# A change to a kernel

A Trainium2 kernel in Tile. Each change is traced through the code before it is run; then its result is given, and at the end why.

## The inputs

From the reference program:

~~~python
D_MODEL = 1024
BATCH = 1
SEQ = 2048
DEPTH = 1
D_DN = 512
DN_HEADS = 4
DN_HEAD_DIM = 128
CONV_WIDTH = 4
CHUNK = 64
D_ATT = 512
ATT_HEADS = 8
ATT_HEAD_DIM = 64
DILATED_PATTERNS = ((128, 1), (512, 4), (2048, 16))
N_BUCKETS = 32
MAX_DISTANCE = 2048
D_MIX = D_DN + D_ATT
D_IN = 4 * D_DN + 2 * DN_HEADS + 4 * D_ATT
EPS = 1e-6
kernel_name = "hybrid_deltanet_dilated_attention_layer"
_drawn_inputs = setup_inputs
def setup_inputs(seed: int = 0) -> dict:
    key = jax.random.key(seed)
    ks = jax.random.split(key, 11)
    x = jax.random.normal(ks[0], (BATCH, SEQ, D_MODEL), jnp.float32)
    norm_w = 1.0 + 0.1 * jax.random.normal(ks[1], (DEPTH, D_MODEL), jnp.float32)
    w_in = jax.random.normal(ks[2], (DEPTH, D_MODEL, D_IN), jnp.float32) * (D_MODEL ** -0.5)
    conv_w = jax.random.normal(ks[3], (DEPTH, CONV_WIDTH, 3 * D_DN), jnp.float32) * (CONV_WIDTH ** -0.5)
    a_log = jnp.log(jax.random.uniform(ks[4], (DEPTH, DN_HEADS), jnp.float32, minval=1.0, maxval=16.0))
    dt = jnp.exp(jax.random.uniform(ks[5], (DEPTH, DN_HEADS), jnp.float32,
                                    minval=math.log(1e-3), maxval=math.log(1e-1)))
    dt_bias = dt + jnp.log(-jnp.expm1(-dt))
    dn_norm_w = 1.0 + 0.1 * jax.random.normal(ks[6], (DEPTH, DN_HEAD_DIM), jnp.float32)
    q_norm_w = 1.0 + 0.1 * jax.random.normal(ks[7], (DEPTH, ATT_HEAD_DIM), jnp.float32)
    k_norm_w = 1.0 + 0.1 * jax.random.normal(ks[8], (DEPTH, ATT_HEAD_DIM), jnp.float32)
    rel_bias = 0.5 * jax.random.normal(ks[9], (ATT_HEADS, N_BUCKETS), jnp.float32)
    w_out = jax.random.normal(ks[10], (DEPTH, D_MIX, D_MODEL), jnp.float32) * (D_MIX ** -0.5)
    return {"x": x, "norm_w": norm_w, "w_in": w_in, "conv_w": conv_w, "a_log": a_log,
            "dt_bias": dt_bias, "dn_norm_w": dn_norm_w, "q_norm_w": q_norm_w,
            "k_norm_w": k_norm_w, "rel_bias": rel_bias, "w_out": w_out}
def setup_inputs(seed=0):
    import zlib
    import numpy as np
    out = dict(_drawn_inputs(seed))
    spreads = {}
    factors = {'q_norm_w': 8.0, 'k_norm_w': 8.0}
    for name, (base, spread) in spreads.items():
        noise = np.random.default_rng([zlib.crc32(name.encode()), seed]).standard_normal(out[name].shape)
        drawn = base * np.exp(spread * noise) if base else spread * noise
        out[name] = __import__('jax').numpy.asarray(drawn.astype(out[name].dtype))
    for name, factor in factors.items():
        out[name] = (out[name] * factor).astype(out[name].dtype)
    return out
~~~

## The kernel

This version passes the check below.

~~~python
import math
from contextlib import ExitStack
import numpy as np
import concourse.bass as bass
import concourse.tile as tile
from concourse import mybir
F32 = mybir.dt.float32
F32R = mybir.dt.float32r
AF = mybir.ActivationFunctionType
ALU = mybir.AluOpType
AX = mybir.AxisListType
PSUM = bass.MemoryType.PSUM
DRAM = bass.MemoryType.DRAM
P = 128
S = 2048
D = 1024
KT = 8
NT = 16
EPS = 1e-6
NEG = -1.0e30
CH = 64
PR1A = (400000, 420000)
PE1A = 300000
PRINV = (440000, 760000)
PGATE = 1900000
PRPREP = 1200000
PROUT = 1000000
PJB = 2
QB, POB, FBB, PRB = 2, 1, 2, 3
CPE = ((0, 1, 0), (1, 0, 1))
EVE = (0, 0, 0)
PATT0 = 2400000
PSPLIT = 1950000
PATTERNS = ((128, 1), (512, 4), (2048, 16))
N_BUCKETS = 32
MAX_DISTANCE = 2048
def make_consts():
    i = np.arange(P)
    same = (i[:, None] // CH) == (i[None, :] // CH)
    ident = np.eye(P)
    tri = same & (i[:, None] <= i[None, :])
    strict = same & (i[:, None] > i[None, :])
    even = np.repeat((i < CH)[:, None], P, 1)
    odd = ~even
    j = (i % CH)[:, None]
    q = np.arange(CH)[None, :]
    mneg = np.where(q >= j, 0.0, NEG)
    id64 = (q == j)
    return np.concatenate([np.asarray(a, np.float32) for a in (ident, mneg, id64, tri, strict, even, odd)], 1)
def t5_bucket(dist):
    max_exact = N_BUCKETS // 2
    d = np.maximum(dist, 1).astype(np.float64)
    large = max_exact + (np.log(d / max_exact) / math.log(MAX_DISTANCE / max_exact)
                         * (N_BUCKETS - max_exact)).astype(np.int32)
    large = np.minimum(large, N_BUCKETS - 1)
    return np.where(dist < max_exact, dist, large).astype(np.int32)
def make_onehot():
    oh = np.zeros((N_BUCKETS + 1, 3, 256), np.float32)
    step = 191 - np.arange(256)
    ok = (step >= 0) & (step <= 128)
    for p, (_, r) in enumerate(PATTERNS):
        b = t5_bucket(np.clip(step, 0, 128) * r)
        oh[b[ok], p, np.nonzero(ok)[0]] = 1.0
        oh[N_BUCKETS, p, ~ok] = NEG
    return oh.reshape(N_BUCKETS + 1, 768)
def dap(t, off, dims):
    return bass.AP(tensor=t.tensor, offset=t.offset + off, ap=[list(d) for d in dims])
def hybrid(tc, xT, x, norm_w, w_in, conv_w, a_log, dt_bias, dn_norm_w, q_norm_w, k_norm_w,
           rel_bias, w_out, consts, onehot, out):
    nc = tc.nc
    opened = []
    def pool(name, bufs=1, side="left", space=None):
        g = tc.tile_pool(name=name, bufs=bufs, side=side, space=space) if space is not None else \
            tc.tile_pool(name=name, bufs=bufs, side=side)
        p = g.__enter__()
        opened.append(g)
        return p, g
    def close(g):
        opened.remove(g)
        g.__exit__(None, None, None)
    dma = nc.sync.dma_start
    dr, _ = pool("dr", space=DRAM)
    qkvT_d = [[dr.tile([P, 32, 2, CH], F32, name=f"cv{w}{p}") for p in range(2)] for w in range(3)]
    zs_d = dr.tile([S, 512], F32, name="zs_d")
    gate_d = [dr.tile([P, S], F32, name=f"gate{p}") for p in range(4)]
    rows_d = dr.tile([4, 4, S], F32, name="rows_d")
    rstd_d = dr.tile([1, S], F32, name="rstd_d")
    A_d = [dr.tile([2, 16, P, CH], F32, name=f"A{i}") for i in range(2)]
    Es_d = [dr.tile([2, 16, P, CH], F32, name=f"Es{i}") for i in range(2)]
    D0_d = [dr.tile([64, 32, 32], F32, name=f"D0{i}") for i in range(2)]
    qkT_d = [[dr.tile([P, S], F32, name=f"qk{w}{p}") for p in range(4)] for w in range(2)]
    v_d = dr.tile([S, 512], F32, name="v_d")
    y_d = dr.tile([S, 512], F32, name="y_d")
    bs_d = dr.tile([8, 3, 64 * 256], F32, name="bs_d")
    ml_d = [[dr.tile([2, 96, CH], F32, name=f"ml{h}{p}") for p in range(4)] for h in range(2)]
    F_d = [[dr.tile([3, 2, 1024], F32, name=f"F{h}{p}") for p in range(4)] for h in range(2)]
    mx_d = dr.tile([4, P, S], F32, name="mx_d")
    acc_d = dr.tile([S, D], F32, name="acc_d")
    cst, _ = pool("cst")
    cs = cst.tile([P, P + 2 * CH], F32, name="cs")
    ident, mneg, id64 = cs[:, :P], cs[:, P:P + CH], cs[:, P + CH:P + 2 * CH]
    nw = cst.tile([P, KT], F32, name="nw")
    cw = cst.tile([P, 12, 4], F32, name="cw")
    rstd = cst.tile([P, NT], F32, name="rstd")
    mhalf = cst.tile([P, 4], F32, name="mhalf")
    nc.vector.memset(mhalf, -0.5)
    phalf = cst.tile([P, 4], F32, name="phalf")
    nc.vector.memset(phalf, 0.5)
    ba = cst.tile([P, 8, NT], F32, name="ba")
    egl = [cst.tile([P, 64], F32, name=f"egl{i}") for i in range(2)]
    gc_u = cst.tile([P, 64], F32, name="gc_u")
    negc_u = cst.tile([P, 64], F32, name="negc_u")
    etl_u = cst.tile([P, 64], F32, name="etl_u")
    beta_u = cst.tile([P, 64], F32, name="beta_u")
    qw = cst.tile([P, 2], F32, name="qw")
    rs2 = cst.tile([P, NT], F32, name="rs2")
    ssqk = cst.tile([P, 64], F32, name="ssqk")
    sA_u = cst.tile([P, 64], F32, name="sA_u")
    ssqq = cst.tile([P, 64], F32, name="ssqq")
    ssqo = cst.tile([P, 64], F32, name="ssqo")
    xp0, xp0_g = pool("xp0", side="right")
    xp1, xp1_g = pool("xp1", side="left")
    xh, xl = {}, {}
    def alloc_x(tb, p_):
        xh[tb] = p_.tile([P, KT, 512], F32R, name=f"xh{tb % 2}")
        xl[tb] = p_.tile([P, KT, 512], F32R, name=f"xl{tb % 2}")
    for tb in range(4):
        alloc_x(tb, xp0 if tb < 2 else xp1)
    wp, wp_g = pool("wp", side="right")
    psA, psA_g = pool("psA", side="right", space=PSUM)
    def load_w(c0, n, eng, alt=None):
        ws = []
        for hf in range(2):
            raw = wp.tile([P, 4, 260], F32, name="wraw", bufs=2)
            dma(raw[:, :, :n], dap(w_in, hf * 512 * 4104 + c0, [[4104, P], [128 * 4104, 4], [1, n]]))
            if alt is not None and hf:
                wh = alt.tile([P, 4, 260], F32R, name="whz")
                wl = alt.tile([P, 4, 260], F32R, name="wlz")
            else:
                wh = wp.tile([P, 4, 260], F32R, name="wh", bufs=3)
                wl = wp.tile([P, 4, 260], F32R, name="wl", bufs=3)
            nc.scalar.activation(wh[:, :, :n], raw[:, :, :n], AF.Copy)
            eng.tensor_tensor(wl[:, :, :n], raw[:, :, :n], wh[:, :, :n].bitcast(F32), op=ALU.subtract)
            ws += [(wh, wl, k) for k in range(4)]
        return ws
    def proj_tok(ps, ws, tt, n):
        tb, o = divmod(tt, 4)
        for kt in range(KT):
            wh, wl, k = ws[kt]
            sh = xh[tb][:, kt, o * P:(o + 1) * P]
            sl = xl[tb][:, kt, o * P:(o + 1) * P]
            nc.tensor.matmul(ps[:, :n], sh, wh[:, k, :n], start=kt == 0, stop=False)
            nc.tensor.matmul(ps[:, :n], sh, wl[:, k, :n], start=False, stop=False)
            nc.tensor.matmul(ps[:, :n], sl, wh[:, k, :n], start=False, stop=kt == KT - 1)
    def proj_ch(ps, ws, c, tb):
        for kt in range(KT):
            wh, wl, k = ws[kt]
            nc.tensor.matmul(ps, wh[:, k, c * P:(c + 1) * P], xh[tb][:, kt, :], start=kt == 0, stop=False)
            nc.tensor.matmul(ps, wh[:, k, c * P:(c + 1) * P], xl[tb][:, kt, :], start=False, stop=False)
            nc.tensor.matmul(ps, wl[:, k, c * P:(c + 1) * P], xh[tb][:, kt, :], start=False, stop=kt == KT - 1)
    sp0, sp0_g = pool("sp0")
    dma(nw, norm_w)
    dnw_b = sp0.tile([P, P], F32, name="dnw_b")
    wz = [load_w(1536, 260, nc.vector), load_w(1796, 260, nc.vector, sp0)]
    nw_b = nw[:, :, None].to_broadcast([P, KT, P])
    def split_x(tt, p_, bufs):
        tb, o = divmod(tt, 4)
        xr = p_.tile([P, 1024], F32, name="big", bufs=bufs).rearrange("p (k c) -> p k c", k=KT)
        dma(xr, dap(xT, tt * P, [[S, P], [128 * S, KT], [1, P]]))
        nc.vector.tensor_tensor(xr, xr, nw_b, op=ALU.mult)
        hs = xh[tb][:, :, o * P:(o + 1) * P]
        nc.scalar.activation(hs, xr, AF.Copy)
        nc.vector.tensor_tensor(xl[tb][:, :, o * P:(o + 1) * P], xr, hs.bitcast(F32), op=ALU.subtract)
    for tt in range(NT):
        split_x(tt, sp0, 2)
        xn = sp0.tile([P, D], F32, name="xn", bufs=2)
        dma(xn, x[tt * P:(tt + 1) * P, :])
        ssq = sp0.tile([P, 1], F32, name="ssq", bufs=2)
        nc.scalar.activation(xn, xn, AF.Square, accum_out=ssq)
        nc.vector.tensor_scalar(ssq, ssq, 1.0 / D, EPS, op0=ALU.mult, op1=ALU.add)
        nc.gpsimd.tensor_tensor(rstd[:, tt:tt + 1], ssq, mhalf[:, :1], op=ALU.pow)
        zt = sp0.tile([P, 512], F32, name="zt", bufs=2)
        for b in range(2):
            ps = psA.tile([P, 512], F32, name="pj", bufs=PJB)
            proj_tok(ps, wz[b], tt, 260)
            n = 260 if b == 0 else 252
            if tt == 0 and b == 0:
                dma(dnw_b, dap(dn_norm_w, 0, [[0, P], [1, P]]))
                dma(cw, conv_w)
                dma(cs, consts[:, :P + 2 * CH])
                for w, src in enumerate((q_norm_w, k_norm_w)):
                    for s_ in range(2):
                        dma(qw[s_ * CH:(s_ + 1) * CH, w:w + 1], dap(src, 0, [[1, CH], [1, 1]]))
                nc.vector.tensor_scalar(qw[:, 0:1], qw[:, 0:1], 0.125, None, op0=ALU.mult)
            nc.scalar.activation(zt[:, b * 260:b * 260 + n], ps[:, :n], AF.Silu, scale=rstd[:, tt:tt + 1])
            if b:
                nc.vector.tensor_scalar(ba[:, :, tt], ps[:, 252:260], rstd[:, tt:tt + 1], None, op0=ALU.mult)
        nc.gpsimd.tensor_tensor(zt.rearrange("p (h d) -> p h d", h=4), zt.rearrange("p (h d) -> p h d", h=4),
                                dnw_b[:, None, :].to_broadcast([P, 4, P]), op=ALU.mult)
        dma(zs_d[tt * P:(tt + 1) * P, :], zt)
    rb = sp0.tile([N_BUCKETS + 1, 8], F32, name="rb")
    nc.vector.memset(rb, 1.0)
    dma(rb[:N_BUCKETS, :], rel_bias)
    oh = sp0.tile([N_BUCKETS + 1, 768], F32, name="oh")
    dma(oh, onehot)
    bv = sp0.tile([8, 3, 256], F32, name="bv")
    for i in range(2):
        pb = psA.tile([P, 512], F32, name="pm", bufs=1)
        n = 512 - 256 * i
        nc.tensor.matmul(pb[:8, :n], rb, oh[:, i * 512:i * 512 + n], start=True, stop=True)
        nc.vector.tensor_copy(bv.rearrange("p a b -> p (a b)")[:, i * 512:i * 512 + n], pb[:8, :n])
    for i in range(3):
        dma(dap(bs_d, i * 64 * 256, [[3 * 64 * 256, 8], [256, 64], [1, 256]]),
            bv[:, i, None, :].to_broadcast([8, 64, 256]))
    pr = psA.tile([P, 512], F32, name="pm", bufs=1)
    nc.tensor.transpose(pr[:NT, :P], rstd, ident)
    rr = sp0.tile([NT, P], F32, name="rr")
    nc.vector.tensor_copy(rr, pr[:NT, :P])
    dma(dap(rstd_d, 0, [[P, NT], [1, P]]), rr)
    close(sp0_g)
    spc, spc_g = pool("spc")
    rstd_b = spc.tile([P, S], F32, name="rstd_b")
    dma(rstd_b, dap(rstd_d, 0, [[0, P], [1, S]]))
    sp1, sp1_g = pool("sp1")
    msk = sp1.tile([P, 4, P], F32, name="msk")
    dma(msk.rearrange("p a b -> p (a b)"), consts[:, P + 2 * CH:])
    def small(name):
        return sp1.tile([P, 64], F32, name=name)
    bt = ba[:, 0:4, :].rearrange("p h t -> p (h t)")
    at = ba[:, 4:8, :]
    be = small("be")
    nc.scalar.activation(be, bt, AF.Exp, scale=-1.0)
    nc.vector.tensor_scalar(be, be, 1.0, None, op0=ALU.add)
    nc.vector.reciprocal(be, be)
    dtb = sp1.tile([P, 4], F32, name="dtb")
    dma(dtb, dap(dt_bias, 0, [[0, P], [1, 4]]))
    ea = sp1.tile([P, 4], F32, name="ea")
    dma(ea, dap(a_log, 0, [[0, P], [1, 4]]))
    nc.scalar.activation(ea, ea, AF.Exp)
    t_, mt, e_, d_, w_, w2, pl, g_ = (small(n) for n in ("t_", "mt", "e_", "d_", "w_", "w2", "pl", "g_"))
    nc.vector.tensor_tensor(t_.rearrange("p (h t) -> p h t", h=4), at, dtb[:, :, None].to_broadcast([P, 4, NT]),
                            op=ALU.add)
    nc.vector.scalar_tensor_tensor(mt, t_, -1.0, t_, op0=ALU.mult, op1=ALU.min)
    nc.scalar.activation(e_, mt, AF.Exp)
    nc.vector.tensor_scalar(d_, e_, 2.0, None, op0=ALU.add)
    nc.vector.reciprocal(d_, d_)
    nc.vector.tensor_tensor(w_, e_, d_, op=ALU.mult)
    nc.vector.tensor_tensor(w2, w_, w_, op=ALU.mult)
    nc.vector.tensor_scalar(pl, w2, 1.0 / 17, None, op0=ALU.mult)
    for k in (15, 13, 11, 9, 7, 5, 3):
        nc.vector.scalar_tensor_tensor(pl, pl, 1.0 / k, w2, op0=ALU.add, op1=ALU.mult)
    nc.vector.scalar_tensor_tensor(pl, pl, 1.0, w_, op0=ALU.add, op1=ALU.mult)
    nc.vector.tensor_scalar(t_, t_, 0.0, None, op0=ALU.max)
    nc.vector.scalar_tensor_tensor(g_, pl, 2.0, t_, op0=ALU.mult, op1=ALU.add)
    nc.vector.scalar_tensor_tensor(g_.rearrange("p (h t) -> p h t", h=4), g_.rearrange("p (h t) -> p h t", h=4), -1.0,
                                   ea[:, :, None].to_broadcast([P, 4, NT]), op0=ALU.mult, op1=ALU.mult)
    pg = psA.tile([P, 512], F32, name="pm", bufs=1)
    for k in range(4):
        nc.tensor.matmul(pg[:, k * 64:(k + 1) * 64], msk[:, k], g_, start=True, stop=True)
    gct = sp1.tile([P, 2, 64], F32, name="gct")
    nc.vector.tensor_copy(gct, pg[:, :P].rearrange("p (k c) -> p k c", k=2))
    for k in range(2):
        nc.scalar.activation(egl[k], pg[:, (2 + k) * 64:(3 + k) * 64], AF.Exp)
    pt_ = psA.tile([P, 512], F32, name="pm", bufs=1)
    for k, src in enumerate((gct[:, 0], gct[:, 1], be)):
        nc.tensor.transpose(pt_[:64, k * P:(k + 1) * P], src, ident)
    rw = sp1.tile([64, 4, P], F32, name="rw")
    nc.vector.tensor_copy(rw[:, 0:3].rearrange("p k c -> p (k c)"), pt_[:64, :3 * P])
    nc.scalar.activation(rw[:, 3], rw[:, 0], AF.Exp)
    dma(dap(rows_d, 0, [[P, 64], [4 * S, 4], [1, P]]), rw)
    ul = sp1.tile([64, 3, P], F32, name="ul")
    for pair in range(2):
        for k in range(3):
            dma(ul[pair * 32:(pair + 1) * 32, k].rearrange("p (s i) -> p s i", s=2),
                dap(rows_d, (k * 4 + 2 * pair) * S, [[CH, 32], [S, 2], [1, CH]]))
    pu = psA.tile([P, 512], F32, name="pm", bufs=1)
    for k in range(3):
        nc.tensor.transpose(pu[:, k * 64:(k + 1) * 64], ul[:, k], ident[:64, :64])
    nc.vector.tensor_copy(gc_u, pu[:, 0:64])
    nc.scalar.activation(negc_u, pu[:, 0:64], AF.Exp)
    nc.vector.tensor_scalar(negc_u, negc_u, -1.0, None, op0=ALU.mult)
    nc.scalar.activation(etl_u, pu[:, 64:128], AF.Exp)
    nc.vector.tensor_copy(beta_u, pu[:, 128:192])
    nc.vector.scalar_tensor_tensor(rs2, rstd, 1.0 / CH, rstd, op0=ALU.mult, op1=ALU.mult)
    close(sp1_g)
    mid, mid_g = pool("mid", side="right")
    def conv_proj(w, pair):
        ws = load_w(w * 512 + pair * 256, 256, nc.gpsimd)
        for c in range(2):
            ct = w * 4 + pair * 2 + c
            prev = None
            for tb in range(4):
                ps = psA.tile([P, 512], F32, name="pj", bufs=PJB)
                proj_ch(ps, ws, c, tb)
                u = spc.tile([P, 3 + 512], F32, name="cu", bufs=2)
                if tb == 0:
                    nc.vector.memset(u[:, :3], 0.0)
                else:
                    nc.vector.tensor_copy(u[:, :3], prev[:, 512:515])
                prev = u
                nc.vector.tensor_tensor(u[:, 3:], ps, rstd_b[:, tb * 512:(tb + 1) * 512], op=ALU.mult)
                y = spc.tile([P, 512], F32, name="cy", bufs=3)
                nc.scalar.mul(y, u[:, 0:512], cw[:, ct, 0:1])
                for i in range(1, 4):
                    nc.vector.scalar_tensor_tensor(y, u[:, i:i + 512], cw[:, ct, i:i + 1], y,
                                                   op0=ALU.mult, op1=ALU.add)
                nc.scalar.activation(y, y, AF.Silu)
                dma(qkvT_d[w][pair][:, tb * 8:(tb + 1) * 8, c, :], y.rearrange("p (c i) -> p c i", i=CH))
    def gate_proj(tbs, p_, rs):
        for g2 in range(2):
            ws = load_w(3592 + g2 * 256, 256, nc.gpsimd)
            for c in range(2):
                for i, tb in enumerate(tbs):
                    ps = psA.tile([P, 512], F32, name="pj", bufs=PJB)
                    proj_ch(ps, ws, c, tb)
                    y = p_.tile([P, 512], F32, name="cy", bufs=3)
                    nc.vector.tensor_tensor(y, ps, rs[:, i * 512:(i + 1) * 512], op=ALU.mult)
                    nc.scalar.activation(y, y, AF.Silu)
                    dma(gate_d[g2 * 2 + c][:, tb * 512:(tb + 1) * 512], y)
    for pair in range(2):
        conv_proj(1, pair)
    psD, psD_g = pool("psD", space=PSUM)
    def stage1a(pair, c0):
        hf, cc = divmod(c0, 16)
        u0 = pair * 32 + c0
        kT = mid.tile([P, 4, 2, CH], F32, name="kT1", bufs=1)
        dma(kT, qkvT_d[1][pair][:, c0:c0 + 4])
        gcr = mid.tile([P, 4 * CH], F32, name="t0", bufs=2)
        for s_ in range(2):
            dma(gcr[s_ * CH:(s_ + 1) * CH, :],
                dap(rows_d, (2 * pair + s_) * S + c0 * CH, [[0, CH], [1, 256]]))
        kk = psD.tile([P, 4, CH], F32, name="A", bufs=2)
        for u in range(4):
            for s_ in range(2):
                ks = kT[:, u, s_]
                nc.tensor.matmul(kk[s_ * CH:(s_ + 1) * CH, u, :], ks, ks, start=True, stop=True)
        pr0 = tc.cur_priority
        tc.cur_priority = pr0 + PE1A
        a4 = mid.tile([P, 4 * CH], F32, name="t1", bufs=2).rearrange("p (u i) -> p u i", u=4)
        E = mid.tile([P, 4 * CH], F32, name="t2", bufs=3).rearrange("p (u i) -> p u i", u=4)
        for u in range(4):
            nc.vector.tensor_tensor_reduce(out=a4[:, u], in0=kk[:, u], in1=id64, scale=1.0, scalar=0.0,
                                           op0=ALU.mult, op1=ALU.add, accum_out=ssqk[:, u0 + u:u0 + u + 1])
            nc.vector.scalar_tensor_tensor(E[:, u], gcr[:, u * CH:(u + 1) * CH], gc_u[:, u0 + u:u0 + u + 1], mneg,
                                           op0=ALU.subtract, op1=ALU.add)
        nc.scalar.activation(E, E, AF.Exp)
        sA = sA_u[:, u0:u0 + 4]
        nc.vector.tensor_scalar(sA, ssqk[:, u0:u0 + 4], EPS, None, op0=ALU.add)
        nc.vector.reciprocal(sA, sA)
        nc.vector.tensor_tensor(sA, sA, beta_u[:, u0:u0 + 4], op=ALU.mult)
        nc.vector.tensor_tensor(E, E, sA[:, :, None].to_broadcast([P, 4, CH]), op=ALU.mult)
        nc.vector.tensor_tensor(a4, kk, E, op=ALU.mult)
        dma(A_d[hf][pair, cc:cc + 4].rearrange("u p i -> p u i"), a4)
        dma(Es_d[hf][pair, cc:cc + 4].rearrange("u p i -> p u i"), E)
        tc.cur_priority = pr0
    def inverse(hf):
        L = mid.tile([P, 1024], F32, name="big", bufs=3).rearrange("p (a b) -> p a b", a=32)
        Tt = mid.tile([P, 1024], F32, name="big", bufs=3).rearrange("p (a b) -> p a b", a=32)
        pr_ = mid.tile([P, 1024], F32, name="big", bufs=3).rearrange("p (a b) -> p a b", a=32)
        for b in range(2):
            dma(L[b * 64:(b + 1) * 64], dap(A_d[hf], b * (32 * CH + 32), [[CH * CH, 64], [CH, 32], [1, 32]]))
        nc.scalar.mul(L, L, -1.0)
        nc.vector.memset(Tt, 0.0)
        nc.vector.memset(Tt.rearrange("p c i -> p (c i)")[:, 0:1024:33], 1.0)
        for i in range(1, 32):
            nc.vector.tensor_tensor(pr_[:, :i, :i], Tt[:, :i, :i], L[:, None, :i, i].to_broadcast([P, i, i]),
                                    op=ALU.mult)
            nc.vector.tensor_reduce(Tt[:, :i, i], pr_[:, :i, :i], axis=AX.X, op=ALU.add)
        D0 = pr_
        nc.vector.tensor_copy(D0[:64], Tt[:64].rearrange("p c i -> p i c"))
        for b in range(2):
            dma(dap(A_d[hf], b * (32 * CH + 32), [[CH * CH, 64], [CH, 32], [1, 32]]), Tt[b * 64:(b + 1) * 64])
        dma(D0_d[hf].rearrange("m i c -> m (i c)"), D0[:64].rearrange("p i c -> p (i c)"))
    for hf in range(2):
        tc.cur_priority = PR1A[hf]
        for c in range(0, 16, 4):
            for p_ in range(2):
                stage1a(p_, hf * 16 + c)
        tc.cur_priority = PRINV[hf]
        inverse(hf)
    tc.cur_priority = 500000
    for w in (0, 2):
        for pair in range(2):
            conv_proj(w, pair)
    gate_proj((2, 3), spc, rstd_b[:, 1024:])
    close(spc_g)
    close(xp1_g)
    dn, dn_g = pool("dn")
    sg, sg_g = pool("sg", side="right")
    rs0 = sg.tile([P, 1024], F32, name="rs0")
    dma(rs0, dap(rstd_d, 0, [[0, P], [1, 1024]]))
    tc.cur_priority = PGATE
    gate_proj((0, 1), sg, rs0)
    close(sg_g)
    def stage2(pair, c0):
        hf, cc = divmod(c0, 16)
        u0 = pair * 32 + c0
        m0 = pair * 32 + cc * 2
        g = {}
        kT = dn.tile([P, 4, 2, CH], F32, name="kT", bufs=3)
        qT = dn.tile([P, 4, 2, CH], F32, name="qT", bufs=2)
        vT = dn.tile([P, 4, 2, CH], F32, name="vT", bufs=1)
        dma(kT, qkvT_d[1][pair][:, c0:c0 + 4])
        dma(qT, qkvT_d[0][pair][:, c0:c0 + 4])
        dma(vT, qkvT_d[2][pair][:, c0:c0 + 4])
        Qd = dn.tile([P, 4, 2, CH], F32, name="Qd", bufs=3)
        for s_ in range(2):
            dma(Qd[:, :, s_], dap(rows_d, (12 + 2 * pair + s_) * S + c0 * CH, [[0, P], [CH, 4], [1, CH]]))
        nc.gpsimd.tensor_tensor(Qd, Qd, qT, op=ALU.mult)
        E = dn.tile([P, 4, CH], F32, name="E2", bufs=2)
        dma(E, Es_d[hf][pair, cc:cc + 4].rearrange("u p i -> p u i"))
        TT = dn.tile([P, 4, CH], F32, name="TT", bufs=3)
        D0 = dn.tile([P, 4, 32], F32, name="D0t", bufs=2)
        Xs = dn.tile([P, 4, 32], F32, name="Xs", bufs=1)
        dma(TT, A_d[hf][pair, cc:cc + 4].rearrange("u p i -> p u i"))
        for s_ in range(2):
            a = s_ * CH
            dma(D0[a:a + 32], dap(D0_d[hf], (m0 + s_) * 1024, [[32, 32], [2048, 4], [1, 32]]))
        px = psD.tile([P, 2, 4, 32], F32, name="A", bufs=2)
        for u in range(4):
            for s_ in range(2):
                a, b = s_ * CH, s_ * CH + 32
                nc.tensor.matmul(px[b:b + 32, 0, u], TT[a:a + 32, u, 32:64], D0[a:a + 32, u], start=True, stop=True)
        for s_ in range(2):
            b = s_ * CH + 32
            nc.vector.tensor_copy(Xs[b:b + 32], px[b:b + 32, 0])
        for u in range(4):
            for s_ in range(2):
                a, b = s_ * CH, s_ * CH + 32
                nc.tensor.matmul(px[a:a + 32, 1, u], Xs[b:b + 32, u], TT[b:b + 32, u, 32:64], start=True, stop=True)
        for s_ in range(2):
            a = s_ * CH
            nc.scalar.mul(TT[a:a + 32, :, 32:64], px[a:a + 32, 1], -1.0)
        pq = psD.tile([P, 2, 4, CH], F32, name="A", bufs=2)
        for u in range(4):
            for s_ in range(2):
                a = s_ * CH
                kc, qc = kT[:, u, s_], qT[:, u, s_]
                nc.tensor.matmul(pq[a:a + CH, 0, u], kc, qc, start=True, stop=True)
                nc.tensor.matmul(pq[a:a + CH, 1, u], qc, qc, start=True, stop=True)
        at_ = dn.tile([P, 4, CH], F32, name="at_", bufs=3)
        nc.vector.tensor_tensor(at_, pq[:, 0], E, op=ALU.mult)
        for u in range(4):
            nc.vector.tensor_tensor_reduce(out=E[:, u], in0=pq[:, 1, u], in1=id64, scale=1.0, scalar=0.0,
                                           op0=ALU.mult, op1=ALU.add, accum_out=ssqq[:, u0 + u:u0 + u + 1])
        sk = dn.tile([P, 2, 4], F32, name="sk", bufs=2)
        nc.vector.tensor_tensor(sk[:, 0], sA_u[:, u0:u0 + 4], etl_u[:, u0:u0 + 4], op=ALU.mult)
        nc.vector.tensor_scalar(sk[:, 1], ssqk[:, u0:u0 + 4], EPS, None, op0=ALU.add)
        nc.gpsimd.tensor_tensor(sk[:, 1], sk[:, 1], phalf[:, :4], op=ALU.pow)
        Ks = dn.tile([P, 4, P], F32, name="Ks", bufs=3)
        kV = dn.tile([P, 4, P], F32, name="kV", bufs=3)
        for w, (src, dst) in enumerate(((kT, Ks), (vT, kV))):
            tp = psD.tile([P, 4, P], F32, name="A", bufs=2)
            for u in range(4):
                nc.tensor.transpose(tp[:, u], src[:, u].rearrange("p s i -> p (s i)"), ident)
            if w == 0:
                nc.vector.tensor_tensor(dst, tp, sk[:, 0, :, None].to_broadcast([P, 4, P]), op=ALU.mult)
            else:
                for u in range(4):
                    nc.scalar.mul(dst[:, u], tp[:, u], sk[:, 1, u:u + 1])
        o4 = dn.tile([P, 4, P], F32, name="o4", bufs=2)
        return dict(kT=kT, Qd=Qd, TT=TT, at=at_, Ks=Ks, kV=kV, o4=o4)
    VNb = []
    for i in range(2):
        VNb.append([dn.tile([P, 2, P], F32, name=f"VN{i}{j}") for j in range(2)])
        for t in VNb[i]:
            nc.gpsimd.memset(t, 0.0)
    Sst = []
    for pair in range(2):
        s0 = dn.tile([P, 2, P], F32, name=f"S{pair}", bufs=2)
        nc.vector.memset(s0, 0.0)
        Sst.append(s0)
    def chain(pair, c, g):
        u = c % 4
        col = pair * 32 + c
        S0 = Sst[pair]
        pcs = psD.tile([P, 4, P], F32, name="C", bufs=2)
        pc, su = pcs[:, 0:2], pcs[:, 2:4]
        po = psD.tile([P, P], F32, name="O", bufs=1)
        for s_ in range(2):
            nc.tensor.matmul(pc[s_ * CH:(s_ + 1) * CH, 0], g["kT"][:, u, s_], S0[:, s_], start=True, stop=True)
        R = dn.tile([P, P], F32, name="R", bufs=2)
        nc.vector.scalar_tensor_tensor(R, pc[:, 0], negc_u[:, col:col + 1], g["kV"][:, u], op0=ALU.mult, op1=ALU.add)
        for s_ in range(2):
            a = slice(s_ * CH, (s_ + 1) * CH)
            nc.tensor.matmul(pc[a, 1], g["TT"][a, u], R[a], start=True, stop=True)
        VN = VNb[pair][c % 2]
        nc.vector.tensor_copy(VN[:CH, 0], pc[:CH, 1])
        nc.scalar.copy(VN[CH:, 1], pc[CH:, 1])
        nc.tensor.matmul(su, g["Ks"][:, u], VN, start=True, stop=True)
        S1 = dn.tile([P, 2, P], F32, name=f"S{pair}", bufs=2)
        for s_ in range(2):
            h = 2 * pair + s_
            nc.vector.scalar_tensor_tensor(S1[:, s_], S0[:, s_], egl[c % 2][:, h * NT + c // 2:h * NT + c // 2 + 1],
                                           su[:, s_], op0=ALU.mult, op1=ALU.add)
        Sst[pair] = S1
        for s_ in range(2):
            a = slice(s_ * CH, (s_ + 1) * CH)
            nc.tensor.matmul(po[a], g["Qd"][:, u, s_], S0[:, s_], start=True, stop=False)
            nc.tensor.matmul(po[a], g["at"][a, u], VN[a, s_], start=False, stop=True)
        jk = dn.tile([P, P], F32, name="jk", bufs=1)
        nc.scalar.copy(g["o4"][:, u], po)
        nc.scalar.activation(jk, po, AF.Square, accum_out=ssqo[:, col:col + 1])
    def dn_out(pair, c0, g):
        u0 = pair * 32 + c0
        zs = dn.tile([P, 4, P], F32, name="zs", bufs=1)
        for s_ in range(2):
            h = 2 * pair + s_
            dma(zs[s_ * CH:(s_ + 1) * CH], dap(zs_d, c0 * CH * 512 + h * P, [[512, CH], [CH * 512, 4], [1, P]]))
        f = dn.tile([P, 2, 4], F32, name="f", bufs=2)
        nc.vector.tensor_scalar(f[:, 0], ssqq[:, u0:u0 + 4], EPS, EPS * P, op0=ALU.add, op1=ALU.mult)
        nc.vector.scalar_tensor_tensor(f[:, 1], ssqo[:, u0:u0 + 4], 1.0 / P, f[:, 0], op0=ALU.mult, op1=ALU.add)
        nc.gpsimd.tensor_tensor(f[:, 1], f[:, 1], mhalf[:, :4], op=ALU.pow)
        for u in range(4):
            nc.vector.scalar_tensor_tensor(g["o4"][:, u], g["o4"][:, u], f[:, 1, u:u + 1], zs[:, u],
                                           op0=ALU.mult, op1=ALU.mult)
        for s_ in range(2):
            h = 2 * pair + s_
            dma(dap(y_d, c0 * CH * 512 + h * P, [[512, CH], [CH * 512, 4], [1, P]]),
                g["o4"][s_ * CH:(s_ + 1) * CH])
    prio = {"chain": 1000000, "prep": PRPREP, "out": PROUT}
    def at_prio(k, f, *args):
        tc.cur_priority = prio[k]
        r = f(*args)
        prio[k] = tc.cur_priority
        return r
    G = {}
    for p_ in range(2):
        G[p_] = at_prio("prep", stage2, p_, 0)
    for c0 in range(0, 32, 4):
        cur = dict(G)
        for u in range(4):
            for p_ in range(2):
                at_prio("chain", chain, p_, c0 + u, cur[p_])
            if u == 0:
                for p_ in range(2):
                    if c0 + 4 < 32:
                        G[p_] = at_prio("prep", stage2, p_, c0 + 4)
        for p_ in range(2):
            at_prio("out", dn_out, p_, c0, cur[p_])
    close(psD_g)
    close(dn_g)
    late = []
    def att_post(w, g2, tt, ps):
        qn = mid.tile([P, 4 * CH], F32, name="t2", bufs=3)
        nc.scalar.copy(qn, ps)
        qn = qn.rearrange("p (h d) -> p h d", h=4)
        sq = mid.tile([P, 4 * CH], F32, name="t0", bufs=2).rearrange("p (h d) -> p h d", h=4)
        nc.gpsimd.tensor_tensor(sq, qn, qn, op=ALU.mult)
        ss = mid.tile([P, 4], F32, name="ss", bufs=4)
        nc.vector.tensor_reduce(ss, sq, axis=AX.X, op=ALU.add)
        nc.vector.tensor_scalar(ss, ss, rs2[:, tt:tt + 1], EPS, op0=ALU.mult, op1=ALU.add)
        nc.gpsimd.tensor_tensor(ss, ss, mhalf[:, :4], op=ALU.pow)
        nc.vector.tensor_scalar(ss, ss, rstd[:, tt:tt + 1], None, op0=ALU.mult)
        nc.vector.tensor_tensor(qn, qn, ss[:, :, None].to_broadcast([P, 4, CH]), op=ALU.mult)
        def rest():
            pt = psA.tile([P, 2, P], F32, name="pm", bufs=1)
            for j in range(2):
                nc.tensor.transpose(pt[:, j, :], qn[:, 2 * j:2 * j + 2, :].rearrange("p h d -> p (h d)"), ident)
            qs = mid.tile([P, 2, P], F32, name="qs", bufs=2)
            nc.scalar.mul(qs, pt, qw[:, w:w + 1])
            for j in range(2):
                dma(qkT_d[w][2 * g2 + j][:, tt * P:(tt + 1) * P], qs[:, j, :])
        late.append(rest)
    def att_proj(hf):
        for g2 in range(2):
            for w in (1, 0, 2):
                ws = load_w(2056 + w * 512 + g2 * 256, 256, nc.gpsimd)
                for tt in range(hf * 8, hf * 8 + 8):
                    ps = psA.tile([P, 512], F32, name="pj", bufs=PJB)
                    proj_tok(ps, ws, tt, 256)
                    ps = ps[:, :256]
                    if w == 2:
                        vs = mid.tile([P, 4 * CH], F32, name="t1", bufs=2)
                        nc.scalar.mul(vs, ps, rstd[:, tt:tt + 1])
                        dma(v_d[tt * P:(tt + 1) * P, g2 * 256:(g2 + 1) * 256], vs)
                        late.append(lambda: None)
                    else:
                        att_post(w, g2, tt, ps)
                    while len(late) > 2:
                        late.pop(0)()
        while late:
            late.pop(0)()
    tc.cur_priority = 2000000
    att_proj(0)
    tc.cur_priority = 2500000
    for tb in (2, 3):
        alloc_x(tb, xp0)
        tc.cur_priority = PSPLIT
        for o in range(4):
            split_x(tb * 4 + o, mid, 3)
    tc.cur_priority = 2500000
    att_proj(1)
    turn = {}
    def att_half(at, kbuf, psT, psX, hf, p):
        R3 = (1, 4, 16)
        T0 = hf * 1024
        nk = 1024 * (hf + 1)
        q1 = at.tile([P, 1024], F32, name="q1", bufs=QB)
        k1 = kbuf[p % 2] if hf else kbuf[0][:, p % 2 * 1024:(p % 2 + 1) * 1024]
        dma(q1, qkT_d[0][p][:, T0:T0 + 1024])
        dma(k1, qkT_d[1][p][:, :nk])
        bias = at.tile([P, 3, 192], F32, name="bias", bufs=2)
        for s_ in range(2):
            for i in range(3):
                dma(bias[s_ * CH:(s_ + 1) * CH, i],
                    dap(bs_d, ((2 * p + s_) * 3 + i) * 64 * 256 + 63, [[255, CH], [1, 192]]))
        ml = at.tile([P, 3, 2, 16], F32, name="ml", bufs=2)
        ops = []
        def psum(name, ring):
            i = turn[name] = turn.get(name, -1) + 1
            ps = ring[i % len(ring)] if hf else psT
            return ps.tile([P, 384], F32, name=name, bufs=sum(r is ps for r in ring) if hf else len(ring) - 1)
        def block(pat, unit, subs, tr, cps, plan, V, pv, c0):
            sc = psum("sc", (psT, psT, psX))
            lo = 0
            off = []
            for q, k, e in subs:
                w = k.shape[1]
                for s_ in range(2):
                    a = slice(s_ * CH, (s_ + 1) * CH)
                    nc.tensor.matmul(sc[a, lo:lo + w], q[a], k[a], start=True, stop=True)
                off.append((lo, w, e))
                lo += w
            pr = at.tile([P, 384], F32, name="pr", bufs=PRB)
            for lo, w, i in off:
                nm = ml[:, pat, 0, unit + i:unit + i + 1]
                nc.vector.tensor_tensor_reduce(out=pr[:, lo:lo + w], in0=sc[:, lo:lo + w], in1=bias[:, pat, 192 - w:],
                                               scale=-1.0, scalar=-NEG, op0=ALU.add, op1=ALU.min, accum_out=nm)
                nc.scalar.activation(pr[:, lo:lo + w], pr[:, lo:lo + w], AF.Exp, bias=nm, scale=-1.0,
                                     accum_out=ml[:, pat, 1, unit + i:unit + i + 1])
            pt = psum("pt", (psT, psX)).rearrange("p (a b) -> p a b", a=3)
            pT = PT[turn["pt"] % len(PT)]
            for i, (lo, w) in enumerate(tr):
                nc.tensor.transpose(pt[:w, i], pr[:, lo:lo + w], ident)
            for i, rows, sl in cps:
                par = unit // 2 % 2
                eng = CPE[par][0 if rows == A_ else 1 + (rows == H)]
                (nc.scalar.copy if eng else nc.vector.tensor_copy)(pT[rows, sl], pt[rows, i])
            for j, (vt, sl, col) in enumerate(plan):
                w = (sl.stop - sl.start) * CH
                st, sp = (True, True) if col is not None else (j == 0, j == len(plan) - 1)
                c1 = c0 + (col or 0)
                for s_ in range(2):
                    a = slice(s_ * CH, (s_ + 1) * CH)
                    nc.tensor.matmul(pv[a, c1:c1 + w], V[:, vt, a], pT[:, sl, a], start=st, stop=sp)
        L, H, A_ = slice(0, 64), slice(64, P), slice(0, P)
        for pat, r in enumerate(R3):
            q, k = (t_.rearrange("p (i c) -> p c i", c=r) for t_ in (q1, k1))
            op = at.tile([P, 1024], F32, name=f"op{pat}", bufs=2)
            ops.append(op)
            V = None
            for tg in range(8):
                if tg % 4 == 0:
                    pv = psT.tile([P, 512], F32, name="pv", bufs=2)
                if pat < 2:
                    ntc = 8 // r
                    c, tl = divmod(tg, ntc)
                    t = hf * ntc + tl
                    tf = max(hf * ntc - 1, 0)
                    nv = (hf + 1) * ntc - tf
                    if r == 1 and tl % 4 == 0:
                        v0 = max(t - 1, 0)
                        n = t + 4 - v0
                        V = at.tile([P, 8, P], F32, name="V", bufs=2)
                        dma(V[:, :n], dap(v_d, v0 * P * 512 + p * P, [[512, P], [P * 512, n], [1, P]]))
                        vo = -v0
                    elif r == 4 and tl == 0:
                        V = at.tile([P, 8, P], F32, name="V", bufs=2)
                        dma(V[:, :nv], dap(v_d, (c + tf * P * r) * 512 + p * P, [[r * 512, P], [r * P * 512, nv], [1, P]]))
                        vo = -tf
                    qc, kc = q[:, c], k[:, c]
                    qe, qo = qc[:, tl * P:tl * P + 64], qc[:, tl * P + 64:(tl + 1) * P]
                    b = t * P
                    if t == 0:
                        subs = ((qe, kc[:, 0:64], 0), (qo, kc[:, 0:128], 1))
                        tr = ((0, 64), (64, P))
                        cps = ((1, A_, 3), (0, L, 2))
                        plan = ((vo, slice(2, 4), None),)
                    else:
                        subs = ((qe, kc[:, b - P:b + 64], 0), (qo, kc[:, b - 64:b + P], 1))
                        tr = ((0, P), (P, P), (2 * P, P))
                        cps = ((slice(0, 3, 2), A_, slice(0, 4, 3)), (1, H, 1), (1, L, 2))
                        plan = ((t - 1 + vo, slice(0, 2), None), (t + vo, slice(2, 4), None))
                else:
                    c = 2 * tg
                    if tg % 4 == 0:
                        V = at.tile([P, 8, P], F32, name="V", bufs=2)
                        if hf == 0:
                            for e in range(2):
                                dma(V[(1 - e) * 64:(2 - e) * 64, :4],
                                    dap(v_d, (c + e) * 512 + p * P, [[r * 512, 64], [2 * 512, 4], [1, P]]))
                        else:
                            dma(V, dap(v_d, c * 512 + p * P, [[r * 512, P], [512, 8], [1, P]]))
                    subs = [(q[:, c + e], k[:, c + e], e) for e in range(2)]
                    if hf == 0:
                        subs.reverse()
                        tr = ((0, P),)
                        cps = ((0, H, 1), (0, L, 2))
                        plan = ((tg % 4, slice(1, 3), None),)
                    else:
                        tr = ((0, P), (P, P))
                        cps = ((slice(0, 2), A_, slice(0, 4, 3)),)
                        i0 = 2 * (tg % 4)
                        plan = ((i0, slice(0, 1), 0), (i0 + 1, slice(3, 4), CH))
                block(pat, tg * 2, subs, tr, cps, plan, V, pv, tg % 4 * P)
                if tg % 4 == 3:
                    (nc.scalar.copy if EVE[pat] else nc.vector.tensor_copy)(op[:, (tg - 3) * P:(tg + 1) * P], pv)
        mp = psum("pt", (psT, psX))
        nc.tensor.transpose(mp[:96, :P], ml.rearrange("p a i b -> p (a i b)"), ident)
        mr = at.tile([96, P], F32, name="mr")
        nc.vector.tensor_copy(mr, mp[:96, :P])
        mld = ml_d[hf][p]
        dma(dap(mld, 0, [[CH, 96], [96 * CH, 2], [1, CH]]), mr.rearrange("p (s q) -> p s q", s=2))
        mm = at.tile([32, 3, 2, CH], F32, name="mm")
        for pat, r in enumerate(R3):
            n = CH // r
            for s_ in range(2):
                dma(mm[s_ * 16:(s_ + 1) * 16, pat].rearrange("p i (c j) -> p (i c) j", c=r),
                    dap(mld, s_ * 96 * CH + pat * 2048, [[n, 16], [1024 // r, 2 * r], [1, n]]))
        def nat(i, pat):
            return mm[:, pat, i].rearrange("p (c j) -> p j c", c=R3[pat])
        def shp(ap, pat):
            return ap.rearrange("p (j c) -> p j c", c=R3[pat])
        M = at.tile([32, CH], F32, name="M")
        e = at.tile([32, 3, CH], F32, name="e")
        lt = at.tile([32, CH], F32, name="lt")
        lp = at.tile([32, CH], F32, name="lp")
        nc.vector.tensor_tensor(shp(M, 1), shp(mm[:, 0, 0], 1), nat(0, 1), op=ALU.min)
        nc.vector.tensor_tensor(shp(M, 2), shp(M, 2), nat(0, 2), op=ALU.min)
        for pat in range(3):
            nc.vector.tensor_tensor(shp(e[:, pat], pat), shp(M, pat), nat(0, pat), op=ALU.subtract)
        nc.scalar.activation(e, e, AF.Exp)
        nc.vector.tensor_tensor(lt, e[:, 0], mm[:, 0, 1], op=ALU.mult)
        for pat in (1, 2):
            nc.vector.tensor_tensor(shp(lp, pat), shp(e[:, pat], pat), nat(1, pat), op=ALU.mult)
            nc.vector.tensor_tensor(lt, lt, lp, op=ALU.add)
        nc.vector.reciprocal(lt, lt)
        nc.vector.tensor_tensor(e, e, lt[:, None, :].to_broadcast([32, 3, CH]), op=ALU.mult)
        Fd = F_d[hf][p]
        dma(dap(Fd, 0, [[CH, 32], [2 * 1024, 3], [1, CH]]), e)
        for qd in range(2):
            Fb = at.tile([P, 3, 512], F32, name="Fb", bufs=FBB)
            for s_ in range(2):
                dma(Fb[s_ * CH:(s_ + 1) * CH], dap(Fd, s_ * 1024 + qd * 512, [[0, CH], [2 * 1024, 3], [1, 512]]))
            gt = at.tile([P, 512], F32, name="gt", bufs=2)
            gsl = slice(T0 + qd * 512, T0 + (qd + 1) * 512)
            dma(gt, gate_d[p][:, gsl])
            nc.vector.tensor_tensor(Fb[:, 0], Fb[:, 0], ops[0][:, qd * 512:(qd + 1) * 512], op=ALU.mult)
            for pat, r in ((1, 4), (2, 16)):
                n = 512 // r
                src = ops[pat].rearrange("p (c j) -> p j c", c=r)[:, qd * n:(qd + 1) * n]
                nc.vector.tensor_tensor(shp(Fb[:, pat], pat), shp(Fb[:, pat], pat), src, op=ALU.mult)
                nc.vector.tensor_tensor(Fb[:, 0], Fb[:, 0], Fb[:, pat], op=ALU.add)
            nc.gpsimd.tensor_tensor(gt, gt, Fb[:, 0], op=ALU.mult)
            dma(mx_d[p, :, gsl], gt)
    at, at_g = pool("at")
    psT, psT_g = pool("psT", space=PSUM)
    K0 = at.tile([P, S], F32, name="K0")
    PT = [at.tile([P, 4, P], F32, name=f"pT{i}") for i in range(3)]
    for t in PT:
        nc.gpsimd.memset(t[:CH, 1], 0.0)
        nc.gpsimd.memset(t[CH:, 2], 0.0)
    tc.cur_priority = PATT0
    for p in range(4):
        att_half(at, [K0], psT, None, 0, p)
    close(mid_g)
    close(wp_g)
    close(xp0_g)
    close(psA_g)
    psX, psX_g = pool("psX", side="right", space=PSUM)
    tc.cur_priority = 3500000
    wo, wo_g = pool("wo", side="right")
    K1 = wo.tile([P, S], F32, name="K1")
    W = []
    for kt in range(KT):
        raw = wo.tile([P, D], F32, name="res", bufs=2)
        dma(raw, w_out[kt * P:(kt + 1) * P, :])
        wh = wo.tile([P, D], F32R, name=f"woh{kt}")
        wl = wo.tile([P, D], F32R, name=f"wol{kt}")
        nc.scalar.activation(wh, raw, AF.Copy)
        nc.vector.tensor_tensor(wl, raw, wh.bitcast(F32), op=ALU.subtract)
        W.append((wh, wl))
    def out_split(src, n, name="mh", bufs=3):
        mh = wo.tile([P, n, P], F32R, name=name, bufs=bufs)
        mlo = wo.tile([P, n, P], F32R, name=name + "l", bufs=bufs)
        nc.scalar.copy(mh, src)
        nc.vector.tensor_tensor(mlo, src, mh.bitcast(F32), op=ALU.subtract)
        return mh, mlo
    def out_mm(ps, bufs, tt, ops, res_src, dst):
        sl = slice(tt * P, (tt + 1) * P)
        res = wo.tile([P, D], F32, name="res", bufs=2)
        dma(res, res_src[sl, :])
        for b in range(2):
            cs_ = slice(b * 512, (b + 1) * 512)
            po = ps.tile([P, 512], F32, name="po", bufs=bufs)
            for i, (h, l, (wh, wl)) in enumerate(ops):
                nc.tensor.matmul(po, h, wh[:, cs_], start=i == 0, stop=False)
                nc.tensor.matmul(po, h, wl[:, cs_], start=False, stop=False)
                nc.tensor.matmul(po, l, wh[:, cs_], start=False, stop=i == len(ops) - 1)
            nc.vector.tensor_tensor(res[:, cs_], po, res[:, cs_], op=ALU.add)
        dma(dst[sl, :], res)
    def dn_ops(ps, name, bufs, tt):
        yt = wo.tile([P, 512], F32, name="yt", bufs=3)
        dma(yt, y_d[tt * P:(tt + 1) * P, :])
        yT = ps.tile([P, 512], F32, name=name, bufs=bufs).rearrange("p (k c) -> p k c", k=4)
        for k in range(4):
            nc.tensor.transpose(yT[:, k], yt[:, k * P:(k + 1) * P], ident)
        h, l = out_split(yT, 4)
        return [(h[:, k], l[:, k], W[k]) for k in range(4)]
    def att_ops(tt, n):
        mt = wo.tile([P, 512], F32, name="yt", bufs=3).rearrange("p (k c) -> p k c", k=4)
        dma(mt[:, :n], mx_d[:n, :, tt * P:(tt + 1) * P].rearrange("k p c -> p k c"))
        h, l = out_split(mt[:, :n], 4) if n == 4 else out_split(mt[:, :n], n, "mq", 3)
        return [(h[:, i], l[:, i], W[4 + i]) for i in range(n)]
    def last_ops(t0):
        mt = wo.tile([P, 512], F32, name="yt", bufs=3).rearrange("p (k c) -> p k c", k=4)
        dma(mt.rearrange("p a b -> p (a b)"), mx_d[3, :, t0 * P:(t0 + 4) * P])
        h, l = out_split(mt, 4, "mw", 2)
        return [[(h[:, i], l[:, i], W[7])] for i in range(4)]
    Q1, Q2 = range(8, 11), range(11, 16)
    tc.cur_priority = 4000000
    for tt in list(range(8)) + list(Q2):
        out_mm(psX, POB, tt, dn_ops(psX, "po", POB, tt), x, acc_d)
    tc.cur_priority = 5000000
    for p in range(4):
        att_half(at, [K0, K1], psT, psX, 1, p)
    tc.cur_priority = 6000000
    for tt in range(8):
        out_mm(psX, POB, tt, att_ops(tt, 4), acc_d, out)
    for tt in Q2:
        out_mm(psX, POB, tt, att_ops(tt, 3), acc_d, acc_d)
    close(psX_g)
    close(psT_g)
    psO, psO_g = pool("psO2", space=PSUM)
    q1 = [dn_ops(psO, "yT", 1, tt) + att_ops(tt, 3) for tt in Q1]
    last = last_ops(8) + last_ops(12)
    for tt, o in zip(Q1, q1):
        out_mm(psO, 7, tt, o + last[tt - 8], x, out)
    for tt in Q2:
        out_mm(psO, 7, tt, last[tt - 8], acc_d, out)
    for g in reversed(list(opened)):
        close(g)
def kernel(x, norm_w, w_in, conv_w, a_log, dt_bias, dn_norm_w, q_norm_w, k_norm_w, rel_bias, w_out):
    import concourse.bacc as _bacc
    from concourse.bass_utils import run_bass_kernel_spmd as _run
    f = np.ascontiguousarray
    arrays = dict(
        xT=f(np.asarray(x)[0].T), x=f(np.asarray(x)[0]),
        norm_w=f(np.asarray(norm_w)[0].reshape(KT, P).T), w_in=f(np.asarray(w_in)[0]),
        conv_w=f(np.asarray(conv_w)[0].reshape(4, 12, P).transpose(2, 1, 0)),
        a_log=f(a_log), dt_bias=f(dt_bias), dn_norm_w=f(dn_norm_w), q_norm_w=f(q_norm_w), k_norm_w=f(k_norm_w),
        rel_bias=f(np.asarray(rel_bias).T), w_out=f(np.asarray(w_out)[0]),
        consts=make_consts(), onehot=make_onehot())
    nc = _bacc.Bacc("TRN2", target_bir_lowering=False, num_devices=1)
    args = {k: nc.dram_tensor("in_" + k, a.shape, mybir.dt.from_np(a.dtype), kind="ExternalInput").ap()
            for k, a in arrays.items()}
    out = nc.dram_tensor("out_0_dram", (S, D), F32, kind="ExternalOutput").ap()
    with tile.TileContext(nc, schedule_with_timeline_sim=True) as tc:
        hybrid(tc, **args, out=out)
    r = _run(nc, [{"in_" + k: a for k, a in arrays.items()}], core_ids=[0])
    return np.asarray(r.results[0]["out_0_dram"]).reshape(1, S, D)
~~~

## The check

Each version is built for the chip and then run in the instruction-level simulator with its race detector on. The run must end, and the outputs must be finite and agree with the reference within bounds. A version can fail by a data race, a semaphore race, a deadlock, NaN or inf, wrong values, a read of memory that it has not written, or a refusal by the build. The simulator fills memory that was never written with NaN and refuses most reads of bytes that still belong to an earlier tile. Tile gives a tile its slot at its first write; tiles of one tag take their slots in the order in which the code first writes them, while other ready work may be reordered; a deadlock over slots is found when the kernel is built.

## Change 1, to the kernel above

~~~diff
--- before.py
+++ after.py
@@ -26,8 +26,9 @@
 PRPREP = 1200000
 PROUT = 1000000
 PJB = 2
-QB, POB, FBB, PRB = 2, 1, 2, 3
-CPE = ((0, 1, 0), (1, 0, 1))
+SC1 = 3
+QB, POB, FBB, PRB = 2, 2, 2, 3
+CPE = ((0, 0, 0), (1, 1, 1))
 EVE = (0, 0, 0)
 PATT0 = 2400000
 PSPLIT = 1950000
@@ -607,12 +608,12 @@
                     dap(bs_d, ((2 * p + s_) * 3 + i) * 64 * 256 + 63, [[255, CH], [1, 192]]))
         ml = at.tile([P, 3, 2, 16], F32, name="ml", bufs=2)
         ops = []
-        def psum(name, ring):
+        def psum(name, ring, nbuf):
             i = turn[name] = turn.get(name, -1) + 1
             ps = ring[i % len(ring)] if hf else psT
-            return ps.tile([P, 384], F32, name=name, bufs=sum(r is ps for r in ring) if hf else len(ring) - 1)
+            return ps.tile([P, 384], F32, name=name, bufs=nbuf)
         def block(pat, unit, subs, tr, cps, plan, V, pv, c0):
-            sc = psum("sc", (psT, psT, psX))
+            sc = psum("sc", (psT, psT, psX) if SC1 == 3 else (psT,), 2)
             lo = 0
             off = []
             for q, k, e in subs:
@@ -629,7 +630,7 @@
                                                scale=-1.0, scalar=-NEG, op0=ALU.add, op1=ALU.min, accum_out=nm)
                 nc.scalar.activation(pr[:, lo:lo + w], pr[:, lo:lo + w], AF.Exp, bias=nm, scale=-1.0,
                                      accum_out=ml[:, pat, 1, unit + i:unit + i + 1])
-            pt = psum("pt", (psT, psX)).rearrange("p (a b) -> p a b", a=3)
+            pt = psum("pt", (psT,), 2).rearrange("p (a b) -> p a b", a=3)
             pT = PT[turn["pt"] % len(PT)]
             for i, (lo, w) in enumerate(tr):
                 nc.tensor.transpose(pt[:w, i], pr[:, lo:lo + w], ident)
@@ -651,8 +652,7 @@
             ops.append(op)
             V = None
             for tg in range(8):
-                if tg % 4 == 0:
-                    pv = psT.tile([P, 512], F32, name="pv", bufs=2)
+                pv = PV
                 if pat < 2:
                     ntc = 8 // r
                     c, tl = divmod(tg, ntc)
@@ -704,9 +704,11 @@
                         i0 = 2 * (tg % 4)
                         plan = ((i0, slice(0, 1), 0), (i0 + 1, slice(3, 4), CH))
                 block(pat, tg * 2, subs, tr, cps, plan, V, pv, tg % 4 * P)
-                if tg % 4 == 3:
-                    (nc.scalar.copy if EVE[pat] else nc.vector.tensor_copy)(op[:, (tg - 3) * P:(tg + 1) * P], pv)
-        mp = psum("pt", (psT, psX))
+                if tg % 2:
+                    c0 = (tg - 1) % 4 * P
+                    (nc.scalar.copy if EVE[pat] else nc.vector.tensor_copy)(op[:, (tg - 1) * P:(tg + 1) * P],
+                                                                            pv[:, c0:c0 + 2 * P])
+        mp = psum("pt", (psT,), 2)
         nc.tensor.transpose(mp[:96, :P], ml.rearrange("p a i b -> p (a i b)"), ident)
         mr = at.tile([96, P], F32, name="mr")
         nc.vector.tensor_copy(mr, mp[:96, :P])
@@ -757,6 +759,7 @@
     at, at_g = pool("at")
     psT, psT_g = pool("psT", space=PSUM)
     K0 = at.tile([P, S], F32, name="K0")
+    PV = psT.tile([P, 512], F32, name="pv", bufs=1)
     PT = [at.tile([P, 4, P], F32, name=f"pT{i}") for i in range(3)]
     for t in PT:
         nc.gpsimd.memset(t[:CH, 1], 0.0)
~~~

### Trace

1. The diff, hunk by hunk.
- Constants: `SC1 = 3` is new, `POB` goes from 1 to 2 (tag `po` in `psX`), and `CPE` becomes `((0, 0, 0), (1, 1, 1))` (engine of the `pT` copies).
- `psum(name, ring, nbuf)`: the buffer count is now passed in instead of being counted from the ring.
- `sc`: ring `(psT, psT, psX) if SC1 == 3 else (psT,)`, count 2.
- `pt`: ring `(psT,)`, count 2, for both the block transposes and `mp`.
- `pv`: the per-four-groups tile is replaced by one tile `PV` in `psT`, `bufs=1`.
- Evacuation: every second `tg`, 256 columns, instead of every fourth, 512 columns.

2. `CPE`. `eng = CPE[par][0 if rows == A_ else 1 + (rows == H)]` indexes 0 to 2 in rows of three, and `par` is 0 or 1. With `par` 0 all copies use `nc.vector.tensor_copy`; with `par` 1 all use `nc.scalar.copy`. Both engines may read PSUM and write SBUF, per the Trainium skill's PSUM page. The source `pt` and destination `pT` are unchanged. This closes on operand legality.

3. `turn["pt"]` and `pT`. `psum` still increments `turn[name]` once per call, so `PT[turn["pt"] % len(PT)]` still walks three tiles. `mp` also advances the counter. The quarters zeroed by `nc.gpsimd.memset(t[:CH, 1], 0.0)` and `nc.gpsimd.memset(t[CH:, 2], 0.0)` must not be overwritten by a copy. For `t == 0` the copies are all rows of slice 3 and the low rows of slice 2; otherwise they are slices 0 and 3, the high rows of 1 and the low rows of 2. Neither set touches a zero quarter. Closed.

4. Evacuation indices. The matmuls go to column `tg % 4 * P`.
- `tg` 0 writes 0:128 and `tg` 1 writes 128:256. At `tg` 1, `c0 = 0`, and `pv[:, 0:256]` goes to `op[:, 0:256]`.
- At `tg` 3, `c0 = 2*128 = 256`, and `pv[:, 256:512]` goes to `op[:, 256:512]`.
- At `tg` 5, `c0 = 4 % 4 * P = 0`, and `pv[:, 0:256]` goes to `op[:, 512:768]`.
- At `tg` 7, `c0 = 256`, and the destination is `op[:, 768:1024]`.

All 1024 columns are covered by freshly written data. `c0` in the loop does not collide with `block`'s own parameter. Closed.

5. Can a matmul overwrite `PV` while a copy still reads it? At `tg` 4 the matmuls rewrite 0:128, which the copy at `tg` 1 read; that is a tracked write-after-read on one tile. At `tg` 2 the matmuls write 256:384 of the bank that the `tg` 1 copy reads at 0:256. These are different bytes of one bank, which the PSUM page says would collide. Tile serializes any same-bank pair of two engines within one tensor, so the two are ordered. Closed at the cost of overlap.

6. Does `start=True` on a later group harm an earlier one in `PV`? For pattern 0, `t > 0`, `plan` has two entries: `j == 0` starts and `j == 1` stops. The two `s_` halves write partitions 0:64 and 64:128, which are different quadrants, so their cleared bits are disjoint. The next block's start clears bits of the bank but not data, and in the code's order the previous group has already received its second matmul. Pattern 2 in the second half uses separate starts with no accumulation. Values hold in code order.

7. PSUM space in the first half. `psA` has `pj` with `PJB` = 2 and `pm` with 1, so 3 banks. `psD` is closed before `psT` opens. `psT` now has `PV` 1, `sc` 2 and `pt` 2, so 5 banks. The sum is 8 of 8. The version before had `pv` 2, `sc` 2 and `pt` `len(ring) - 1` = 1, also 5. It fits exactly.

8. PSUM space in the second half. `close(psA_g)` precedes `psX`, giving back 3 banks. `psT` stays open until `close(psT_g)`, after `close(psX_g)`, and still holds 5 banks: `sc` 2, `pt` 2, `pv` 1. What does `psX` ask for?
- `out_mm(psX, POB, ...)` and `dn_ops(psX, "po", POB, tt)` use tag `po` with `bufs=2` and [128, 512] F32, 2048 bytes each: 2 banks.
- `att_half(at, [K0, K1], psT, psX, 1, p)` sets `hf` to 1, so `ps = ring[i % len(ring)]`. With `SC1 == 3` the ring is `(psT, psT, psX)`, and every call whose counter is 2 mod 3 takes `psX`. It then runs `ps.tile([P, 384], F32, name="sc", bufs=2)`: 2 slots.

A slot of 384 F32 is 1536 bytes, and PSUM tiles are padded to one bank, so `sc` takes 2 banks in `psX`. Does any call land there? `sc` is called 8 groups × 3 patterns × 4 `p` = 96 times in the second half, so 32 of them take `psX`. Thus `psX` needs 4 banks.

9. The sum. `psT` 5 × 2048 = 10240 bytes and `psX` 4 × 2048 = 8192 bytes, 18432 in all per partition. The PSUM page gives 8 banks of 2 KiB, 16384 bytes, so it exceeds by one bank. The passing code is checked by the same method: `psX` had `po` 1, `sc` `sum(r is ps)` = 1 and `pt` 1, so 3; `psT` had `sc` 2, `pt` 1 and `pv` 2, so 5; total 8. The method agrees with a version that fits.

10. Could the excess be avoided? Without padding, `psT` would take 4 × 1536 + 2048 = 8192 and `psX` 2 × 1536 + 4096 = 7168, which would fit in 16384. Padding to a bank rules that out. Could `po` and `sc` share slots? They carry different names, hence different tags, in the same pool. Could `psX` grow into `psT`? `psT` is still used by `att_half` of the second half. The finding of step 9 stands.

11. The remaining pool, `psO2`, opens after both close: `yT` 1 and `po` 7, total 8. SBUF tiles are unchanged.

12. Weighing. The index changes and the single `PV` close in steps 4 to 6. The PSUM demand of 9 banks while `psT` and `psX` are both open is independent of schedule and is met in the build, before any instruction runs. The forecast is a refusal for lack of PSUM space.

Verdict before the run: the build refuses it (chance of passing: 5 in 100).

### Result

The version was refused by the build.

~~~text
ValueError: Not enough space for pool "psX" with 8 kb per partition, max_allocated=0 in MemoryType.PSUM. There was 3 banks left
  Pool allocated at kernel.py:76
  line 863, in kernel: hybrid(tc, **args, out=out)
  line 846, in hybrid: close(g)
  line 81, in close: g.__exit__(None, None, None)
~~~

## Trying a fix

Steps 8 and 9 found this: the message's 8 kb for `psX` are `po` 2 plus `sc` 2 banks, and its 3 banks left are 8 minus the 5 of `psT`. The `sc` count of 2 suits `psT`; `psX`, one ring place in three, needs 1.

~~~diff
--- before.py
+++ after.py
@@ -612,5 +612,5 @@
             i = turn[name] = turn.get(name, -1) + 1
             ps = ring[i % len(ring)] if hf else psT
-            return ps.tile([P, 384], F32, name=name, bufs=nbuf)
+            return ps.tile([P, 384], F32, name=name, bufs=nbuf if ps is psT else 1)
         def block(pat, unit, subs, tr, cps, plan, V, pv, c0):
             sc = psum("sc", (psT, psT, psX) if SC1 == 3 else (psT,), 2)
~~~

`psX` now takes `po` 2 and `sc` 1, 3 banks, beside the 5 of `psT`: 8 of 8. The `sc` slots match the passing version's three, so no new slot deadlock is expected. What the refusal hid is the single `PV`: its groups share one bank and rest on TensorE queue order, as four groups already did in one `pv`, and its copies are tracked. That residual risk is small. Chance of passing: 87 in 100.

The patched version passed the check.

The run confirms that `psX` with `po` 2 and `sc` 1 fits beside `psT`, and that the single `PV` and the new `CPE` pass the check together; none of these hunks was tested alone, nor was the patched version run on a chip. The patch cures the fault and gives up only the second `sc` slot in `psX`. By the same count, setting `SC1` to another value, which keeps `sc` out of `psX`, or returning `POB` to 1 would also fit; neither was run.

## Why change 1 failed

The deciding rule is that Tile pads every PSUM tile slot to a whole bank, and that the slots of all pools open at once share the eight banks per partition that the PSUM page of the Trainium skill gives. Before the change, `sum(r is ps for r in ring)` counted the slots for each pool by its places in the ring, and `POB` was 1, so the two open pools filled the eight banks exactly.

On a chip. The build refuses this version, so no program exists and nothing reaches a chip.

The trace in hindsight. The cause was reached as it happened, and steps 8 and 9 decided it. Step 9's recount of the passing kernel also holds, as does step 8's 32 of 96 `sc` calls in `psX`. The message bears out step 10 on padding: unpadded slots in `psX` would have asked for 7168 bytes, not for four banks. Step 3's list of copies is wrong for pattern 2, which copies only the high rows of slice 1 and the low rows of slice 2 in the first half, and only slices 0 and 3 in the second; its conclusion holds, since these too leave the zero quarters alone. Step 5, on one `PV` bank shared by matmuls and copies, rested on Tile's tracking, and step 6 on the code order of the matmuls. The refusal did not test them; the patched version keeps `PV` and passed the check.

To carry over. When a change replaces a computed buffer count by a fixed one in a helper that serves several PSUM pools, add up the bank-padded slots of every tag in each pool open at the same time, including tags that reach a pool only through a rotating ring.
